# Expert phase: down projection recast as three float32r products of split high and low parts, with new buffers and semaphores

A Trainium2 kernel in raw Bass, reviewed for correctness before it was run.

## The reference

~~~python
import jax, jax.numpy as jnp
from jax import lax
import numpy as np
D_MODEL = 1024
BATCH = 1
SEQ = 2048
DEPTH = 2
N_META = 16
BLOCK = 128
ROPE_THETA = 10000.0
NORM_EPS = 1e-6
NEG_INF = -1e30
A_HEADS = 16
A_KV_HEADS = 2
A_HEAD_DIM = D_MODEL // A_HEADS
A_GROUP = A_HEADS // A_KV_HEADS
A_WINDOW = 128
A_Q_W = A_HEADS * A_HEAD_DIM
A_KV_W = A_KV_HEADS * A_HEAD_DIM
A_QKV = A_Q_W + 2 * A_KV_W
B_HEADS = 16
B_NOPE = 64
B_ROPE = 32
B_V = 64
B_Q_RANK = D_MODEL // 4
B_KV_RANK = D_MODEL // 8
B_IN = B_Q_RANK + B_KV_RANK + B_ROPE
N_GROUPS = 4
EXPERTS_PER_GROUP = 8
N_EXPERTS = N_GROUPS * EXPERTS_PER_GROUP
TOP_K = 2
D_EXPERT = D_MODEL // 4
MOE_BLOCK = 128
N_A_LAYERS = (DEPTH + 1) // 2
N_B_LAYERS = DEPTH // 2
kernel_name = "hybrid_swa_sink_mla_hier_moe_meta"
def rms_norm(x, g):
    xf = x.astype(jnp.float32)
    y = xf * lax.rsqrt(jnp.mean(xf * xf, axis=-1, keepdims=True) + NORM_EPS)
    return (y * g.astype(jnp.float32)).astype(x.dtype)
def rope_tables(length, dim):
    inv_freq = 1.0 / (ROPE_THETA ** (jnp.arange(0, dim, 2, dtype=jnp.float32) / dim))
    ang = jnp.arange(length, dtype=jnp.float32)[:, None] * inv_freq[None, :]
    return jnp.cos(ang), jnp.sin(ang)
def apply_rope(x, cos, sin):
    half = x.shape[-1] // 2
    xf = x.astype(jnp.float32)
    x1, x2 = xf[..., :half], xf[..., half:]
    return jnp.concatenate([x1 * cos - x2 * sin, x2 * cos + x1 * sin], axis=-1).astype(x.dtype)
def sink_softmax(s, sink):
    m = jnp.maximum(jnp.max(s, axis=-1, keepdims=True), sink)
    p = jnp.exp(s - m)
    return p / (jnp.sum(p, axis=-1, keepdims=True) + jnp.exp(sink - m))
def swa_sink_attention(h, w_qkv, b_qkv, sinks, w_o, b_o):
    B, L, _ = h.shape
    n_blk = (L - N_META) // BLOCK
    qkv = h @ w_qkv + b_qkv
    q = qkv[..., :A_Q_W].reshape(B, L, A_KV_HEADS, A_GROUP, A_HEAD_DIM)
    k = qkv[..., A_Q_W:A_Q_W + A_KV_W].reshape(B, L, A_KV_HEADS, A_HEAD_DIM)
    v = qkv[..., A_Q_W + A_KV_W:].reshape(B, L, A_KV_HEADS, A_HEAD_DIM)
    cos, sin = rope_tables(L, A_HEAD_DIM)
    q = apply_rope(q, cos[:, None, None], sin[:, None, None]) * (A_HEAD_DIM ** -0.5)
    k = apply_rope(k, cos[:, None], sin[:, None])
    sink = sinks.astype(jnp.float32).reshape(A_KV_HEADS, A_GROUP, 1, 1)
    qm, km, vm = q[:, :N_META], k[:, :N_META], v[:, :N_META]
    causal_m = jnp.tril(jnp.ones((N_META, N_META), dtype=bool))
    s_m = jnp.einsum('bqkgd,bskd->bkgqs', qm, km).astype(jnp.float32)
    p_m = sink_softmax(jnp.where(causal_m, s_m, NEG_INF), sink).astype(v.dtype)
    o_m = jnp.einsum('bkgqs,bskd->bqkgd', p_m, vm).reshape(B, N_META, A_Q_W)
    qr = q[:, N_META:].reshape(B, n_blk, BLOCK, A_KV_HEADS, A_GROUP, A_HEAD_DIM)
    kr = k[:, N_META:].reshape(B, n_blk, BLOCK, A_KV_HEADS, A_HEAD_DIM)
    vr = v[:, N_META:].reshape(B, n_blk, BLOCK, A_KV_HEADS, A_HEAD_DIM)
    def band(t, t_meta):
        prev = jnp.concatenate([jnp.zeros_like(t[:, :1]), t[:, :-1]], axis=1)
        meta = jnp.broadcast_to(t_meta[:, None], (B, n_blk) + t_meta.shape[1:])
        return jnp.concatenate([meta, prev, t], axis=2)
    kb, vb = band(kr, km), band(vr, vm)
    i = jnp.arange(BLOCK)[:, None]
    j = jnp.arange(BLOCK)[None, :]
    blk = jnp.arange(n_blk)[:, None, None]
    prev_ok = ((BLOCK + i - j) < A_WINDOW)[None] & (blk > 0)
    cur_ok = ((j <= i) & ((i - j) < A_WINDOW))[None]
    mask = jnp.concatenate([
        jnp.ones((n_blk, BLOCK, N_META), dtype=bool),
        jnp.broadcast_to(prev_ok, (n_blk, BLOCK, BLOCK)),
        jnp.broadcast_to(cur_ok, (n_blk, BLOCK, BLOCK))], axis=-1)
    s = jnp.einsum('bnqkgd,bnskd->bnkgqs', qr, kb).astype(jnp.float32)
    p = sink_softmax(jnp.where(mask[:, None, None], s, NEG_INF), sink).astype(v.dtype)
    o_r = jnp.einsum('bnkgqs,bnskd->bnqkgd', p, vb).reshape(B, n_blk * BLOCK, A_Q_W)
    o = jnp.concatenate([o_m, o_r], axis=1)
    return o @ w_o + b_o
def mla_attention(h, w_in, q_norm, kv_norm, w_uq, w_ukv, w_o):
    B, L, _ = h.shape
    n_blk = (L - N_META) // BLOCK
    c = h @ w_in
    c_q = c[..., :B_Q_RANK]
    c_kv = c[..., B_Q_RANK:B_Q_RANK + B_KV_RANK]
    k_pe = c[..., B_Q_RANK + B_KV_RANK:]
    q = (rms_norm(c_q, q_norm) @ w_uq).reshape(B, L, B_HEADS, B_NOPE + B_ROPE)
    kv = (rms_norm(c_kv, kv_norm) @ w_ukv).reshape(B, L, B_HEADS, B_NOPE + B_V)
    q_nope, q_pe = q[..., :B_NOPE], q[..., B_NOPE:]
    k_nope, v = kv[..., :B_NOPE], kv[..., B_NOPE:]
    cos, sin = rope_tables(L, B_ROPE)
    scale = (B_NOPE + B_ROPE) ** -0.5
    q_nope = q_nope * scale
    q_pe = apply_rope(q_pe, cos[:, None], sin[:, None]) * scale
    k_pe = apply_rope(k_pe, cos, sin)
    causal_m = jnp.tril(jnp.ones((N_META, N_META), dtype=bool))
    s_m = (jnp.einsum('bqhd,bshd->bhqs', q_nope[:, :N_META], k_nope[:, :N_META])
           + jnp.einsum('bqhd,bsd->bhqs', q_pe[:, :N_META], k_pe[:, :N_META])).astype(jnp.float32)
    p_m = jax.nn.softmax(jnp.where(causal_m, s_m, NEG_INF), axis=-1).astype(v.dtype)
    o_m = jnp.einsum('bhqs,bshd->bqhd', p_m, v[:, :N_META]).reshape(B, N_META, B_HEADS * B_V)
    qn_blocks = q_nope[:, N_META:].reshape(B, n_blk, BLOCK, B_HEADS, B_NOPE).transpose(1, 0, 2, 3, 4)
    qp_blocks = q_pe[:, N_META:].reshape(B, n_blk, BLOCK, B_HEADS, B_ROPE).transpose(1, 0, 2, 3, 4)
    k_pos = jnp.arange(L)
    def attend_block(args):
        qn, qp, b = args
        q_pos = N_META + b * BLOCK + jnp.arange(BLOCK)
        s = (jnp.einsum('bqhd,bshd->bhqs', qn, k_nope)
             + jnp.einsum('bqhd,bsd->bhqs', qp, k_pe)).astype(jnp.float32)
        s = jnp.where(k_pos[None, :] <= q_pos[:, None], s, NEG_INF)
        p = jax.nn.softmax(s, axis=-1).astype(v.dtype)
        return jnp.einsum('bhqs,bshd->bqhd', p, v)
    o_r = lax.map(attend_block, (qn_blocks, qp_blocks, jnp.arange(n_blk)))
    o_r = o_r.transpose(1, 0, 2, 3, 4).reshape(B, n_blk * BLOCK, B_HEADS * B_V)
    o = jnp.concatenate([o_m, o_r], axis=1)
    return o @ w_o
def hierarchical_moe(h, w_group, b_group, w_router, b_router, w_gate, w_up, w_down):
    B, L, D = h.shape
    T = B * L
    x = h.reshape(T, D)
    g_prob = jax.nn.softmax((x @ w_group).astype(jnp.float32) + b_group.astype(jnp.float32), axis=-1)
    g_p, g_idx = lax.top_k(g_prob, 1)
    e_logits = ((x @ w_router).astype(jnp.float32) + b_router.astype(jnp.float32)).reshape(T, N_GROUPS, EXPERTS_PER_GROUP)
    e_logits = jnp.take_along_axis(e_logits, g_idx[:, :, None], axis=1)[:, 0]
    e_prob = jax.nn.softmax(e_logits, axis=-1)
    e_p, e_idx = lax.top_k(e_prob, TOP_K)
    weights = g_p * e_p / jnp.sum(e_p, axis=-1, keepdims=True)
    expert_ids = g_idx * EXPERTS_PER_GROUP + e_idx
    n_slots = T * TOP_K
    slot_expert = expert_ids.reshape(-1)
    slot_token = jnp.repeat(jnp.arange(T), TOP_K)
    slot_weight = weights.reshape(-1)
    order = jnp.argsort(slot_expert)
    se, st, sw = slot_expert[order], slot_token[order], slot_weight[order]
    counts = jnp.bincount(slot_expert, length=N_EXPERTS)
    starts = jnp.cumsum(counts) - counts
    padded = (counts + MOE_BLOCK - 1) // MOE_BLOCK * MOE_BLOCK
    pends = jnp.cumsum(padded)
    pstarts = pends - padded
    dest = pstarts[se] + jnp.arange(n_slots) - starts[se]
    n_blocks = -(-(n_slots + N_EXPERTS * (MOE_BLOCK - 1)) // MOE_BLOCK)
    buf = jnp.zeros((n_blocks * MOE_BLOCK, D), x.dtype).at[dest].set(x[st])
    block_expert = jnp.minimum(jnp.searchsorted(pends, jnp.arange(n_blocks) * MOE_BLOCK, side='right'), N_EXPERTS - 1)
    def expert_block(args):
        xb, e = args
        return (jax.nn.silu(xb @ w_gate[e]) * (xb @ w_up[e])) @ w_down[e]
    y_buf = lax.map(expert_block, (buf.reshape(n_blocks, MOE_BLOCK, D), block_expert)).reshape(-1, D)
    y = jax.ops.segment_sum(y_buf[dest] * sw[:, None].astype(y_buf.dtype), st, num_segments=T)
    return y.reshape(B, L, D)
def setup_inputs(seed: int = 0) -> dict:
    key = jax.random.key(seed)
    ks = iter(jax.random.split(key, 32))
    f32 = jnp.float32
    def nrm(shape):
        return jax.random.normal(next(ks), shape, f32)
    def dense(shape, fan_in):
        return nrm(shape) * (fan_in ** -0.5)
    def gain(shape):
        return 1.0 + 0.02 * nrm(shape)
    return {
        "x": nrm((BATCH, SEQ, D_MODEL)),
        "meta_tokens": nrm((N_META, D_MODEL)),
        "attn_norm": gain((DEPTH, D_MODEL)),
        "ffn_norm": gain((DEPTH, D_MODEL)),
        "final_norm": gain((D_MODEL,)),
        "a_w_qkv": dense((N_A_LAYERS, D_MODEL, A_QKV), D_MODEL),
        "a_b_qkv": 0.02 * nrm((N_A_LAYERS, A_QKV)),
        "a_sinks": 0.5 * nrm((N_A_LAYERS, A_HEADS)),
        "a_w_o": dense((N_A_LAYERS, A_Q_W, D_MODEL), A_Q_W),
        "a_b_o": 0.02 * nrm((N_A_LAYERS, D_MODEL)),
        "b_w_in": dense((N_B_LAYERS, D_MODEL, B_IN), D_MODEL),
        "b_q_norm": gain((N_B_LAYERS, B_Q_RANK)),
        "b_kv_norm": gain((N_B_LAYERS, B_KV_RANK)),
        "b_w_uq": dense((N_B_LAYERS, B_Q_RANK, B_HEADS * (B_NOPE + B_ROPE)), B_Q_RANK),
        "b_w_ukv": dense((N_B_LAYERS, B_KV_RANK, B_HEADS * (B_NOPE + B_V)), B_KV_RANK),
        "b_w_o": dense((N_B_LAYERS, B_HEADS * B_V, D_MODEL), B_HEADS * B_V),
        "moe_w_group": dense((DEPTH, D_MODEL, N_GROUPS), D_MODEL),
        "moe_b_group": 0.01 * nrm((DEPTH, N_GROUPS)),
        "moe_w_router": dense((DEPTH, D_MODEL, N_EXPERTS), D_MODEL),
        "moe_b_router": 0.01 * nrm((DEPTH, N_EXPERTS)),
        "moe_w_gate": dense((DEPTH, N_EXPERTS, D_MODEL, D_EXPERT), D_MODEL),
        "moe_w_up": dense((DEPTH, N_EXPERTS, D_MODEL, D_EXPERT), D_MODEL),
        "moe_w_down": dense((DEPTH, N_EXPERTS, D_EXPERT, D_MODEL), D_EXPERT),
    }
def reference(x, meta_tokens, attn_norm, ffn_norm, final_norm,
              a_w_qkv, a_b_qkv, a_sinks, a_w_o, a_b_o,
              b_w_in, b_q_norm, b_kv_norm, b_w_uq, b_w_ukv, b_w_o,
              moe_w_group, moe_b_group, moe_w_router, moe_b_router,
              moe_w_gate, moe_w_up, moe_w_down):
    B = x.shape[0]
    meta = jnp.broadcast_to(meta_tokens[None].astype(x.dtype), (B, N_META, D_MODEL))
    h = jnp.concatenate([meta, x], axis=1)
    for i in range(DEPTH):
        hn = rms_norm(h, attn_norm[i])
        if i % 2 == 0:
            j = i // 2
            mix = swa_sink_attention(hn, a_w_qkv[j], a_b_qkv[j], a_sinks[j], a_w_o[j], a_b_o[j])
        else:
            j = i // 2
            mix = mla_attention(hn, b_w_in[j], b_q_norm[j], b_kv_norm[j], b_w_uq[j], b_w_ukv[j], b_w_o[j])
        h = h + mix
        h = h + hierarchical_moe(rms_norm(h, ffn_norm[i]), moe_w_group[i], moe_b_group[i],
                                 moe_w_router[i], moe_b_router[i],
                                 moe_w_gate[i], moe_w_up[i], moe_w_down[i])
    return rms_norm(h, final_norm)[:, N_META:]
_drawn_inputs = setup_inputs
def setup_inputs(seed=0):
    import zlib
    import numpy as np
    out = dict(_drawn_inputs(seed))
    spreads = {}
    factors = {'final_norm': 2.877,
     'a_sinks': 6.854,
     'b_q_norm': 5.696,
     'b_kv_norm': 6.176,
     'moe_b_group': 3.599}
    for name, (base, spread) in spreads.items():
        noise = np.random.default_rng([zlib.crc32(name.encode()), seed]).standard_normal(out[name].shape)
        drawn = base * np.exp(spread * noise) if base else spread * noise
        out[name] = __import__('jax').numpy.asarray(drawn.astype(out[name].dtype))
    for name, factor in factors.items():
        out[name] = (out[name] * factor).astype(out[name].dtype)
    return out
~~~

## The kernel before

This version passed the check below.

Parts that the change does not touch are left out, as marked.

~~~python
import math
from contextlib import ExitStack
import concourse.bass as bass
import numpy as np
from concourse import mybir
F32 = mybir.dt.float32
BF16 = mybir.dt.bfloat16
I32 = mybir.dt.int32
U32 = mybir.dt.uint32
ALU = mybir.AluOpType
ACT = mybir.ActivationFunctionType
AX = mybir.AxisListType
P = 128
D = 1024
DC = D // P
SEQ = 2048
META = 16
NT = 1 + SEQ // P
ROWS = NT * P
EPS = 1e-6
MASKED = -1e30
HEADS, HD = 16, 64
QW, KVW = HEADS * HD, 2 * HD
QKV = QW + 2 * KVW
BAND = META + 2 * P
A_SCALE = HD ** -0.5
QR, KVR, ROPE = D // 4, D // 8, 32
B_IN = QR + KVR + ROPE
QD = HD + ROPE
B_SCALE = QD ** -0.5
KEYS = META + SEQ
GROUPS, PER, EXPERTS = 4, 8, 32
FE = D // 4
FC = FE // P
CAP = 160
OVER = -(-(KEYS - CAP) // P)
STRIDE = CAP + OVER * P
SLOTS = EXPERTS * STRIDE + 2 * P
TC = [(0, P), (P, CAP - P)]
class At:
# ... lines 41 to 54 left out
    @property
    def uses(self):
        return self.c // 2 if self.turn is None else self.turn * (self.unroll // 2) + self.c // 2
    @property
# ... lines 59 to 74 left out
class Space:
# ... lines 76 to 81 left out
    def sb(self, name, shape, dt=F32):
        return self.ctx.enter_context(self.nc.sbuf_tensor(f"{self.tag}_{name}", shape, dt))
    def ps(self, name, shape, dt=F32):
        return self.ctx.enter_context(self.nc.psum_tensor(f"{self.tag}_{name}", shape, dt))
    def sem(self, name):
        self.taken.append(self.nc.alloc_semaphore(f"{self.tag}_{name}"))
# ... lines 88 to 98 left out
def attention_a(nc, io, dram):
    with ExitStack() as ctx:
        s = Space(nc, ctx, "aa")
        NG = 2
        PAIRS = HEADS // 2
        ITEMS = PAIRS + NG
        GI = ITEMS // NG
        GW = [512, 512, QKV - 1024]
# ... lines 107 to 139 left out
        S = s.ps("S", [P, 4, 512])
        O = s.ps("O", [P, 2, 512])
# ... lines 142 to 169 left out
        def item(m):
            g, r = divmod(m, GI)
            return g, (4 * g + r if r < 4 else None)
        def copy_flipped(eng, copy, j, m, done):
            g, p = item(m)
            n = 4 * P if p is not None else P
            eng.wait_ge(flipped, j.count(ITEMS, m + 1))
            if m >= 2 or j.after(1):
                eng.wait_ge(summed, j.count(ITEMS, m - 1))
            copy(pT[:, m % 2, 0:n], mm[:, m % 2, 0:n]).then_inc(done, 1)
        with nc.Block() as block:
            @block.sync
# ... lines 182 to 228 left out
            def _(pool):
# ... lines 230 to 243 left out
                def step(i):
                    if i.back(-1).live():
                        norm(i.back(-1))
                    if i.live():
# ... lines 248 to 255 left out
                        nc.gpsimd.tensor_copy(vband[:, i.slot, 1, :], qkv[:, QW + KVW:QKV])
                        pool.wait_ge(cs_in[i.slot], (i.uses + 1) * 16)
                        cos = cs[:, i.slot, 0:HD].unsqueeze(1).to_broadcast([P, 18, HD])
                        nsin = cs[:, i.slot, HD:HD + HD // 2].unsqueeze(1).to_broadcast([P, 18, HD // 2])
# ... lines 260 to 274 left out
            def _(act):
                def square(i):
                    if i.after(2):
                        act.wait_ge(xn_ready, i.count(1, -1))
                    act.wait_ge(x_in[i.slot], (i.uses + 1) * 16)
                    if i.turn is None and i.c == 0:
                        act.wait_ge(zeroed, 1)
                    nc.scalar.activation(xsq[:, :], x[:, i.slot, :], ACT.Square, accum_out=ssq[:, i.slot:i.slot + 1])
                    act.drain().then_inc(squared, 1)
                def step(i):
                    if i.live():
                        for b in range(2):
                            act.wait_ge(proj_done, i.count(8, 1 + b))
                            nc.scalar.copy(xT[:, 4 * b:4 * b + 4, :].rearrange("p c t -> p (c t)"), mm[:, b, :]).then_inc(act_copied, 1)
                    if i.back(-1).live():
                        square(i.back(-1))
                    j = i.back(1)
                    if j.live():
                        for k in range(ITEMS + 2):
                            if k < PAIRS:
# ... lines 295 to 302 left out
                                if k % 4 == 3:
                                    act.drain()
                                    if g == 1 or j.after(1):
                                        act.wait_ge(flipped, j.count(ITEMS, GI * g))
                                    nc.scalar.copy(pmeta[:, :].rearrange("p (h k) -> p h k", k=META), prob[:, g, :, 0:META]).then_inc(meta_packed, 1)
                            if k >= 2 and k % 2:
                                copy_flipped(act, nc.scalar.copy, j, k - 2, pT_act)
# ... lines 310 to 313 left out
                    if i.live():
                        for b in range(2):
                            act.wait_ge(proj_done, i.count(8, 6 + b))
                            nc.scalar.copy(qT[:, i.slot, 4 * b:4 * b + 4, :].rearrange("p c t -> p (c t)"), mm[:, 1 - b, :]).then_inc(act_copied, 1)
                        act.wait_ge(proj_done, i.count(8, 8))
                        if i.turn is None and i.c == 0:
                            act.wait_ge(zeroed, 1)
                            nc.scalar.copy(kmeta[:, :], mm[:, 1, 0:META])
                        else:
                            nc.scalar.copy(kband[:, i.slot, META:META + P], kband[:, 1 - i.slot, META + P:BAND])
                            nc.scalar.copy(kband[:, i.slot, 0:META], kmeta[:, :])
                        nc.scalar.copy(kband[:, i.slot, META + P:BAND], mm[:, 1, 0:P]).then_inc(act_copied, 1)
                        act.drain().then_inc(k_ready, 1)
                over_steps(act, -1, NT + 1, 4, NT - 1, step)
            @block.vector
            def _(dve):
# ... lines 330 to 337 left out
                def step(i):
# ... lines 339 to 350 left out
                    if j.live():
                        for k in range(ITEMS + 3):
# ... lines 353 to 368 left out
                            if k in (8, 12):
# ... lines 370 to 378 left out
                                if j.after(2):
                                    dve.wait_ge(o_out[j.slot], j.uses * 16)
                                nc.vector.tensor_tensor(
                                    o[:, j.slot, 512 * g:512 * g + 512].rearrange("p (h d) -> p h d", d=HD),
# ... lines 383 to 386 left out
            def _(pe):
                pe.wait_ge(consts, 16 * 6)
                def step(i):
# ... lines 390 to 406 left out
                    if j.live():
                        pe.wait_ge(k_ready, j.count(1, 1))
                        pe.wait_ge(roped, j.count(1, 1))
                        pe.wait_ge(mask_in[j.slot], (j.uses + 1) * 16)
                        if j.turn is None and j.c == 0:
                            pe.wait_ge(vm_ready, 16 * 16)
# ... lines 413 to 466 left out
def project_and_route(nc, io, dram, keep, layer):
    with ExitStack() as ctx:
        s = Space(nc, ctx, f"pr{layer}")
        first = layer == 0
        NL = GROUPS + EXPERTS
# ... lines 472 to 518 left out
        TO = s.ps("TO", [P, 2, 512])
        PR = s.ps("PR", [P, 2, 512])
        TX = s.ps("TX", [P, 2, 512])
        LG = s.ps("LG", [P, 512])
        RK = s.ps("RK", [P, 512])
        consts = s.sem("consts")
        NCONST = 10 if first else 9
        NCLEAR = 4 if first else 1
# ... lines 527 to 553 left out
        with nc.Block() as block:
            @block.sync
            def _(sp):
# ... lines 557 to 575 left out
                def load(i):
# ... lines 577 to 579 left out
                    if i.after(2):
                        sp.wait_ge(h_ready, i.back(2).count(2, 2))
                    if not first:
                        sp.dma_start(res[:, i.slot, :], rows(dram["h"], i)).then_inc(res_in[i.slot], 16)
# ... lines 584 to 587 left out
                def step(i):
# ... lines 589 to 593 left out
                    if j.live():
                        sp.wait_ge(h_ready, j.count(2, 2))
                        sp.dma_start(rows(dram["h"], j), h[:, j.slot, :]).then_inc(h_out[j.slot], 16)
                        sp.wait_ge(xn_ready, j.count(1, 1))
# ... lines 598 to 603 left out
            def _(pool):
# ... lines 605 to 616 left out
                def bias(i):
                    pool.wait_ge(res_in[i.slot], (i.uses + 1) * 16)
                    nc.gpsimd.tensor_tensor(res[:, i.slot, :], res[:, i.slot, :], bo[:, :], ALU.add).then_inc(biased, 1)
                def step(i):
# ... lines 621 to 641 left out
            def _(act):
                act.wait_ge(consts, 16 * NCONST)
                def step(i):
                    n = i.back(-1)
                    if n.live():
                        for b in range(2):
                            act.wait_ge(flipped_o, n.count(2, 1 + b))
                            nc.scalar.copy(oT[:, 4 * b:4 * b + 4, :].rearrange("p c t -> p (c t)"), TO[:, b, :]).then_inc(copied_o, 1)
                    j = i.back(1)
                    if j.live():
                        for b in range(2):
                            act.wait_ge(flipped_x, j.count(2, 1 + b))
                            nc.scalar.copy(xT[:, 4 * b:4 * b + 4, :].rearrange("p c t -> p (c t)"), TX[:, b, :]).then_inc(copied_x, 1)
                    if i.live():
                        act.wait_ge(h_ready, i.count(2, 2))
                        nc.scalar.activation(hsq[:, :], h[:, i.slot, :], ACT.Square, accum_out=ssq[:, i.slot:i.slot + 1])
                        act.drain().then_inc(squared, 1)
# ... lines 659 to 667 left out
            def _(dve):
# ... lines 669 to 716 left out
                def place_tile(j):
                    dve.wait_ge(ranked, j.count(1, 1))
                    if j.after(2):
                        dve.wait_ge(scattered[j.slot], j.uses * 32)
                    about = info[:, tile_at(j), :].rearrange("p a k -> p (a k)")
                    nc.vector.tensor_tensor(place[:, :], RK[:, 0:EXPERTS], run[:, :], ALU.add)
# ... lines 723 to 732 left out
                def step(i):
                    if i.live():
                        for b in range(2):
                            dve.wait_ge(projected, i.count(2, 1 + b))
                            if b == 0:
                                if first:
                                    dve.wait_ge(biased, i.count(1, 1))
                                else:
                                    dve.wait_ge(res_in[i.slot], (i.uses + 1) * 16)
                                if i.after(2):
                                    dve.wait_ge(h_out[i.slot], i.uses * 16)
                            nc.vector.tensor_tensor(h[:, i.slot, 512 * b:512 * b + 512], PR[:, b, :], res[:, i.slot, 512 * b:512 * b + 512],
                                                    ALU.add).then_inc(h_ready, 1)
                    j = i.back(1)
                    if j.live():
                        route(j)
                    if i.live():
                        dve.wait_ge(rstd_ready, i.count(1, 1))
                        dve.wait_ge(h_ready, i.count(2, 2))
                        if i.after(2):
                            dve.wait_ge(xn_out[i.slot], i.uses * 16)
                        nc.vector.scalar_tensor_tensor(out=xn[:, i.slot, :], in0=h[:, i.slot, :], scalar=rstd[:, i.slot:i.slot + 1],
                                                       in1=gain[:, :], op0=ALU.mult, op1=ALU.mult).then_inc(xn_ready, 1)
# ... lines 756 to 767 left out
            def _(pe):
                pe.wait_ge(consts, 16 * NCONST)
                def step(i):
                    if i.live():
                        for b in range(2):
                            pe.wait_ge(copied_o, i.count(2, 2))
                            if i.after(1):
                                pe.wait_ge(h_ready, i.back(1).count(2, 1 + b))
                            for c in range(DC):
                                last = nc.tensor.matmul(PR[:, b, :], oT[:, c, :], wo[:, c, 512 * b:512 * b + 512],
# ... lines 778 to 787 left out
                    if n.live():
                        pe.wait_ge(o_in[n.slot], (n.uses + 1) * 16)
                        for b in range(2):
                            if n.after(1):
                                pe.wait_ge(copied_o, i.count(2, 1 + b))
                            for c in range(4 * b, 4 * b + 4):
                                last = nc.tensor.transpose(TO[:, b, P * (c % 4):P * (c % 4) + P], o[:, n.slot, P * c:P * c + P], ident[:, :])
                            last.then_inc(flipped_o, 1)
                    j = i.back(1)
                    if j.live():
                        pe.wait_ge(xn_ready, j.count(1, 1))
                        for b in range(2):
                            if j.after(1):
                                pe.wait_ge(copied_x, j.back(1).count(2, 1 + b))
                            for c in range(4 * b, 4 * b + 4):
                                last = nc.tensor.transpose(TX[:, b, P * (c % 4):P * (c % 4) + P], xn[:, j.slot, P * c:P * c + P], ident[:, :])
                            last.then_inc(flipped_x, 1)
                        pe.wait_ge(copied_x, j.count(2, 2))
                        if j.after(1):
                            pe.wait_ge(emaxed, j.count(1, 0))
                        for c in range(DC):
                            last = nc.tensor.matmul(LG[:, 0:NL], xT[:, c, :], wr[:, c, :], start=(c == 0), stop=(c == DC - 1))
                        last.then_inc(scored, 1)
                over_steps(pe, -1, 2 + NT, 4, NT - 1, step)
def experts(nc, io, dram, keep, layer):
    with ExitStack() as ctx:
        s = Space(nc, ctx, f"ex{layer}")
        XB = [(0, 3), (3, 6), (6, 8)]
        ident = s.sb("ident", [P, P])
        wg = s.sb("wg", [P, 2, DC, FE])
        wu = s.sb("wu", [P, 2, DC, FE])
        wd = s.sb("wd", [P, 2, FC, D])
        slot = s.sb("slot", [P, 4, 2, 2], I32)
        prow = s.sb("prow", [P, 4, 2], I32)
        x = s.sb("x", [P, 2, 2, D])
        xT = s.sb("xT", [P, 2, DC, CAP])
        act_g = s.sb("act_g", [P, 2, FC, CAP])
        hT = s.sb("hT", [P, 2, FC, CAP])
        y = s.sb("y", [P, 2, 2, D])
        T = s.ps("T", [P, 2, 512])
        G = s.ps("G", [P, 2, 512])
        U = s.ps("U", [P, 2, 512])
        Y = s.ps("Y", [P, 2, 512])
        consts = s.sem("consts")
        held = s.sem("held")
        slot_in = s.sems("slot_in", 4)
        listed = s.sem("listed")
        gu_in = s.sems("gu_in", 2)
        d_in = s.sems("d_in", 2)
        x_in = s.sems("x_in", 2)
        flipped = s.sem("flipped")
        x_act = s.sem("x_act")
        x_dve = s.sem("x_dve")
        gated = s.sem("gated")
        silued = s.sem("silued")
        h_ready = s.sem("h_ready")
        downed = s.sem("downed")
        y_act = s.sem("y_act")
        y_dve = s.sem("y_dve")
        y_out = s.sems("y_out", 2)
        slots = dram["slot"][0:EXPERTS * STRIDE, :].rearrange("(e r) a -> e r a", r=STRIDE)
        def pick(t, e):
            return t[e.c] if e.turn is None else t[bass.ds(e.n, 1)].rearrange("a p n -> (a p) n")
        with nc.Block() as block:
            @block.sync
            def _(sp):
                sp.dma_start(ident[:, :], io["ident"]).then_inc(consts, 16)
                def slots_of(e):
                    if e.after(4):
                        sp.wait_ge(listed, e.back(4).count(1, 1))
                    for t, (lo, n) in enumerate(TC):
                        sp.dma_start(slot[0:n, e.slot4, t, :], pick(slots[:, lo:lo + n, :], e)).then_inc(slot_in[e.slot4], 16)
                def step(e):
                    if e.c == 0:
                        slots_of(e)
                        slots_of(e.back(-1))
                    if e.back(-2).live(EXPERTS):
                        slots_of(e.back(-2))
                    if e.live(EXPERTS):
                        if e.after(2):
                            sp.wait_ge(gated, e.back(2).count(1, 1))
                        sp.dma_start(wg[:, e.slot, :, :].rearrange("p c f -> p (c f)"),
                                     pick(io["moe_w_gate"][layer].rearrange("e (p c) f -> e p (c f)", c=DC), e)).then_inc(gu_in[e.slot], 16)
                        sp.dma_start(wu[:, e.slot, :, :].rearrange("p c f -> p (c f)"),
                                     pick(io["moe_w_up"][layer].rearrange("e (p c) f -> e p (c f)", c=DC), e)).then_inc(gu_in[e.slot], 16)
                    f = e.back(1)
                    if f.live(EXPERTS):
                        if f.after(2):
                            sp.wait_ge(downed, f.back(2).count(4, 4))
                        sp.dma_start(wd[:, f.slot, :, :].rearrange("p c f -> p (c f)"),
                                     pick(io["moe_w_down"][layer].rearrange("e (p c) f -> e p (c f)", c=FC), f)).then_inc(d_in[f.slot], 16)
                over_steps(sp, 0, 1 + EXPERTS, 6, EXPERTS - 2, step, unroll=4)
            @block.gpsimd
            def _(pool):
                nc.gpsimd.memset(prow[:, :, :], 2 * ROWS)
                pool.drain()
                def gather(e):
                    pool.wait_ge(slot_in[e.slot4], (e.uses4 + 1) * 32)
                    if e.after(2):
                        pool.wait_ge(flipped, e.back(2).count(3, 3))
                    if e.after(4):
                        pool.wait_ge(y_out[e.slot], e.back(2).uses * 32)
                    pool.sem_inc(held, 1)
                    for t, (lo, n) in enumerate(TC):
                        pool.indirect_dma_start(x[0:n, e.slot, t, :], None, dram["xn"],
                                                bass.IndirectOffsetOnAxis(ap=slot[0:n, e.slot4, t, 0:1], axis=0)).then_inc(x_in[e.slot], 16)
                    for t, (lo, n) in enumerate(TC):
                        nc.gpsimd.tensor_copy(prow[0:n, e.slot4, t:t + 1], slot[0:n, e.slot4, t, 1:2])
                    pool.wait_ge(x_in[e.slot], (e.uses + 1) * 32)
                    pool.sem_inc(held, 1)
                    pool.drain().then_inc(listed, 1)
                def step(e):
                    if e.c == 0:
                        gather(e)
                    if e.back(-1).live(EXPERTS):
                        gather(e.back(-1))
                    f = e.back(2)
                    if f.live(EXPERTS):
                        pool.wait_ge(y_act, f.count(2, 2))
                        pool.wait_ge(y_dve, f.count(2, 2))
                        pool.sem_inc(held, 1)
                        for t, (lo, n) in enumerate(TC):
                            pool.indirect_dma_start(dram["y"], bass.IndirectOffsetOnAxis(ap=prow[0:n, f.slot4, t:t + 1], axis=0),
                                                    y[0:n, f.slot, t, :], None, bounds_check=2 * ROWS - 1, oob_is_err=False).then_inc(y_out[f.slot], 16)
                over_steps(pool, 0, 2 + EXPERTS, 6, EXPERTS - 2, step, unroll=4)
                for b in range(2):
                    pool.wait_ge(y_out[b], 32 * (EXPERTS // 2))
            @block.scalar
            def _(act):
                def step(e):
                    if e.live(EXPERTS):
                        for b in (0, 2):
                            lo, hi = XB[b]
                            act.wait_ge(flipped, e.count(3, b + 1))
                            nc.scalar.copy(xT[:, e.slot, lo:hi, :].rearrange("p c t -> p (c t)"), T[:, (b % 2 + e.c) % 2, 0:CAP * (hi - lo)]).then_inc(x_act, 1)
                    f = e.back(1)
                    if f.live(EXPERTS):
                        act.wait_ge(gated, f.count(1, 1))
                        if f.after(2):
                            act.wait_ge(h_ready, f.back(2).count(1, 1))
                        nc.scalar.activation(act_g[:, f.slot, :, :].rearrange("p c t -> p (c t)"), G[:, f.slot, 0:FC * CAP], ACT.Silu).then_inc(silued, 1)
                    g = e.back(2)
                    if g.live(EXPERTS):
                        if g.after(2):
                            act.wait_ge(y_out[g.slot], g.uses * 32)
                        for t, (lo, n) in enumerate(TC):
                            act.wait_ge(downed, g.count(4, 2 * t + 1))
                            nc.scalar.copy(y[0:n, g.slot, t, 0:512], Y[0:n, 0, :]).then_inc(y_act, 1)
                over_steps(act, 0, 2 + EXPERTS, 4, EXPERTS, step, unroll=4)
            @block.vector
            def _(dve):
                def step(e):
                    if e.live(EXPERTS):
                        lo, hi = XB[1]
                        dve.wait_ge(flipped, e.count(3, 2))
                        nc.vector.tensor_copy(xT[:, e.slot, lo:hi, :].rearrange("p c t -> p (c t)"), T[:, (1 + e.c) % 2, 0:CAP * (hi - lo)]).then_inc(x_dve, 1)
                    f = e.back(1)
                    if f.live(EXPERTS):
                        dve.wait_ge(silued, f.count(1, 1))
                        if f.after(2):
                            dve.wait_ge(downed, f.back(2).count(4, 4))
                        nc.vector.tensor_tensor(hT[:, f.slot, :, :].rearrange("p c t -> p (c t)"), act_g[:, f.slot, :, :].rearrange("p c t -> p (c t)"),
                                                U[:, f.slot, 0:FC * CAP], ALU.mult).then_inc(h_ready, 1)
                    g = e.back(2)
                    if g.live(EXPERTS):
                        if g.after(2):
                            dve.wait_ge(y_out[g.slot], g.uses * 32)
                        for t, (lo, n) in enumerate(TC):
                            dve.wait_ge(downed, g.count(4, 2 * t + 2))
                            nc.vector.tensor_copy(y[0:n, g.slot, t, 512:D], Y[0:n, 1, :]).then_inc(y_dve, 1)
                over_steps(dve, 0, 2 + EXPERTS, 4, EXPERTS, step, unroll=4)
            @block.tensor
            def _(pe):
                pe.wait_ge(consts, 16)
                def step(e):
                    if e.live(EXPERTS):
                        pe.wait_ge(x_in[e.slot], (e.uses + 1) * 32)
                        for b, (lo, hi) in enumerate(XB):
                            if b == 0 and e.after(1):
                                pe.wait_ge(x_dve, e.count(1, 0))
                            if b == 1 and e.after(1):
                                pe.wait_ge(x_act, e.count(2, 0))
                            if b == 2:
                                pe.wait_ge(x_act, e.count(2, 1))
                            for c in range(lo, hi):
                                for t, (at, n) in enumerate(TC):
                                    xc = x[0:n, e.slot, t, :].rearrange("p (q c) -> p c q", c=DC)[:, c, :]
                                    last = nc.tensor.transpose(T[:, (b + e.c) % 2, CAP * (c - lo) + at:CAP * (c - lo) + at + n], xc, ident[0:n, 0:n])
                            last.then_inc(flipped, 1)
                    f = e.back(1)
                    if f.live(EXPERTS):
                        pe.wait_ge(gu_in[f.slot], (f.uses + 1) * 32)
                        pe.wait_ge(x_act, f.count(2, 2))
                        pe.wait_ge(x_dve, f.count(1, 1))
                        if f.after(2):
                            pe.wait_ge(h_ready, f.back(2).count(1, 1))
                        for w, out in ((wg, G), (wu, U)):
                            for k in range(FC):
                                for c in range(DC):
                                    wk = w[:, f.slot, c, :].rearrange("p (q k) -> p k q", k=FC)[:, k, :]
                                    last = nc.tensor.matmul(out[:, f.slot, CAP * k:CAP * k + CAP], wk, xT[:, f.slot, c, :],
                                                            start=(c == 0), stop=(c == DC - 1))
                        last.then_inc(gated, 1)
                    g = e.back(2)
                    if g.live(EXPERTS):
                        pe.wait_ge(d_in[g.slot], (g.uses + 1) * 16)
                        pe.wait_ge(h_ready, g.count(1, 1))
                        for t, (lo, n) in enumerate(TC):
                            for b in range(2):
                                if t == 1 or g.after(1):
                                    pe.wait_ge(y_dve if b else y_act, g.count(2, t))
                                for k in range(FC):
                                    last = nc.tensor.matmul(Y[0:n, b, :], hT[:, g.slot, k, lo:lo + n], wd[:, g.slot, k, 512 * b:512 * b + 512],
                                                            start=(k == 0), stop=(k == FC - 1))
                                last.then_inc(downed, 1)
                over_steps(pe, 0, 2 + EXPERTS, 4, EXPERTS, step, unroll=4)
def combine_and_project_b(nc, io, dram, keep):
    with ExitStack() as ctx:
        s = Space(nc, ctx, "pb")
        win = s.sb("win", [P, DC, B_IN])
        wuq = s.sb("wuq", [P, QR // P, HEADS * QD])
        wuk = s.sb("wuk", [P, HEADS * HD])
        wuv = s.sb("wuv", [P, HEADS * HD])
        gain = s.sb("gain", [P, D])
        gq = s.sb("gq", [P, QR])
        gkv = s.sb("gkv", [P, KVR])
        ident = s.sb("ident", [P, P])
        half = s.sb("half", [P, 2])
        h = s.sb("h", [P, 2, D])
        y = s.sb("y", [P, 2, 2, D])
        cs = s.sb("cs", [P, 4, 2 * ROPE])
        hsq = s.sb("hsq", [P, D])
        ssq = s.sb("ssq", [P, 2])
        rstd = s.sb("rstd", [P, 2])
        xn = s.sb("xn", [P, D])
        xT = s.sb("xT", [P, DC, P])
        c = s.sb("c", [P, 2, B_IN])
        cssq = s.sb("cssq", [P, 2, 2])
        crstd = s.sb("crstd", [P, 2, 2])
        cn = s.sb("cn", [P, 2, QR + KVR])
        kpe = s.sb("kpe", [P, 2, ROPE])
# ... lines 1029 to 1036 left out
        B = s.ps("B", [P, 8, 512])
# ... lines 1038 to 1063 left out
        NCONST = 8
# ... lines 1065 to 1068 left out
        with nc.Block() as block:
            @block.sync
            def _(sp):
# ... lines 1072 to 1080 left out
                def load(i):
                    if i.after(2):
                        sp.wait_ge(xn_ready, i.back(2).count(1, 1))
                        sp.wait_ge(h_out[i.slot], i.uses * 16)
                    sp.dma_start(h[:, i.slot, :], rows(dram["h"], i)).then_inc(h_in[i.slot], 16)
                    sp.dma_start(y[:, i.slot, :, :].rearrange("p k d -> p (k d)"),
# ... lines 1087 to 1173 left out
            def _(act):
                act.wait_ge(consts, 16 * NCONST)
                def step(i):
                    if i.live():
                        act.wait_ge(flipped, i.count(2, 1))
                        nc.scalar.copy(xT[:, 0:4, :].rearrange("p c t -> p (c t)"), B[:, 0, :]).then_inc(x_act, 1)
                    h_next = i.back(-1)
                    if h_next.live():
# ... lines 1182 to 1184 left out
                    if i.live():
                        act.wait_ge(latent, i.count(1, 1))
                        if i.after(2):
                            act.wait_ge(cn_ready, i.back(2).count(1, 1))
                            act.wait_ge(kpe_ready, i.back(2).count(1, 1))
                        nc.scalar.copy(c[:, i.slot, :], B[:, 2, 0:B_IN]).then_inc(c_ready, 1)
                        act.drain()
                        nc.scalar.activation(hsq[:, 0:QR], c[:, i.slot, 0:QR], ACT.Square, accum_out=cssq[:, i.slot, 0:1])
# ... lines 1193 to 1195 left out
                    if j.live():
                        act.wait_ge(kp, j.count(2, 1))
                        if j.after(2):
                            act.wait_ge(k_out[j.slot], j.uses * 48)
                        nc.scalar.copy(kT[:, j.slot, 0:4, :].rearrange("p c t -> p (c t)"), B[:, 4, :]).then_inc(k_act, 1)
                        act.wait_ge(vp, j.count(2, 1))
                        if j.after(2):
                            act.wait_ge(v_out[j.slot], j.uses * 16)
                        nc.scalar.copy(v[:, j.slot, 0:512], B[:, 6, :]).then_inc(v_act, 1)
                        for a in (0, 2):
                            act.wait_ge(qp, j.count(3, a + 1))
                            nc.scalar.copy(q[:, j.slot, 512 * a:512 * a + 512], B[:, a, :]).then_inc(q_act, 1)
                    k = i.back(2)
                    if k.live():
                        for a in (0, 2):
                            act.wait_ge(qflipped, k.count(4, a + 1))
                            if a == 0 and k.after(2):
                                act.wait_ge(q_out[k.slot], k.uses * 16)
                            nc.scalar.copy(qT[:, k.slot, 4 * a:4 * a + 4, :].rearrange("p c t -> p (c t)"), B[0:QD, 3 + a, :]).then_inc(qT_act, 1)
                over_steps(act, -1, 2 + NT, 4, NT - 1, step, unroll=4)
            @block.vector
            def _(dve):
                dve.wait_ge(consts, 16 * NCONST)
                def normalise(i):
                    dve.wait_ge(h_in[i.slot], (i.uses + 1) * 16)
                    dve.wait_ge(y_in[i.slot], (i.uses + 1) * 16)
                    for k in range(2):
                        w = keep["weights"][:, :, k][:, tile_at(i)]
# ... lines 1224 to 1233 left out
                def step(i):
# ... lines 1235 to 1240 left out
                    if j.live():
                        dve.wait_ge(cflipped, j.count(1, 1))
                        nc.vector.tensor_copy(cT[:, :, :].rearrange("p c t -> p (c t)"), B[:, 3, 0:3 * P])
                        if j.after(2):
                            dve.wait_ge(k_out[j.slot], j.uses * 48)
                        nc.vector.tensor_copy(kpeT[:, j.slot, :], B[0:ROPE, 3, 3 * P:4 * P])
                        dve.drain().then_inc(cT_ready, 1)
# ... lines 1248 to 1250 left out
                        if j.after(2):
                            dve.wait_ge(v_out[j.slot], j.uses * 16)
                        nc.vector.tensor_copy(v[:, j.slot, 512:D], B[:, 7, :]).then_inc(v_dve, 1)
                        dve.wait_ge(qp, j.count(3, 2))
# ... lines 1255 to 1265 left out
                    if k.live():
                        for a in (1, 3):
                            dve.wait_ge(qflipped, k.count(4, a + 1))
                            if a == 1 and k.after(2):
                                dve.wait_ge(q_out[k.slot], k.uses * 16)
                            nc.vector.tensor_copy(qT[:, k.slot, 4 * a:4 * a + 4, :].rearrange("p c t -> p (c t)"), B[0:QD, 3 + a, :]).then_inc(qT_dve, 1)
                over_steps(dve, -1, 2 + NT, 4, NT - 1, step, unroll=4)
# ... lines 1273 to 1341 left out
def attention_b(nc, io, dram):
    PAIRS = HEADS // 2
    CK = 4
    NC = 1 + NT // CK
# ... lines 1346 to 1353 left out
    NU = len(units)
    pair_units = [(hs, *u) for hs in range(2) for u in units]
    PU = 2 * NU
    chunks_of = [sum(u[0] == t for u in units) for t in range(NT)]
    with ExitStack() as ctx:
# ... lines 1359 to 1378 left out
        S = s.ps("S", [P, 3, 512])
        PT = s.ps("PT", [P, 3, 512])
        O = s.ps("O", [P, 2, 512])
        consts = s.sem("consts")
        NCONST = 5
# ... lines 1384 to 1407 left out
        with nc.Block() as block:
# ... lines 1409 to 1459 left out
            def weigh_at():
                return {NU + 8: 0, PU + 2: 1}
            def copy_flipped(eng, copy, pair, u, done):
                hs, t, c, lo, n, pieces = pair_units[u]
                eng.wait_ge(flipped, pair.count(PU, u + 1))
# ... lines 1465 to 1596 left out
def expert_block(nc, io, dram, layer, e, start):
    with ExitStack() as ctx:
# ... lines 1599 to 1609 left out
        T = s.ps("T", [P, 2, 512])
        G = s.ps("G", [P, 512])
        U = s.ps("U", [P, 512])
        Y = s.ps("Y", [P, 2, 512])
# ... lines 1614 to 1618 left out
        with nc.Block() as block:
            @block.sync
            def _(sp):
# ... lines 1622 to 1626 left out
                sp.dma_start(wd[:, :, :].rearrange("p c f -> p (c f)"),
                             of_expert(io["moe_w_down"][layer].rearrange("e (p c) f -> e p (c f)", c=FC))).then_inc(d_in, 16)
            @block.gpsimd
            def _(pool):
# ... lines 1631 to 1633 left out
                pool.indirect_dma_start(dram["y"], bass.IndirectOffsetOnAxis(ap=slot[:, 1:2], axis=0), y[:, :], None,
                                        bounds_check=2 * ROWS - 1, oob_is_err=False).then_inc(y_out, 16)
                pool.wait_ge(y_out, 16)
            @block.scalar
            def _(act):
                for b in range(2):
                    act.wait_ge(flipped, b + 1)
                    nc.scalar.copy(xT[:, 4 * b:4 * b + 4, :].rearrange("p c t -> p (c t)"), T[:, b, :]).then_inc(copied, 1)
                act.wait_ge(gated, 1)
                nc.scalar.activation(act_g[:, :, :].rearrange("p c t -> p (c t)"), G[:, 0:FC * P], ACT.Silu).then_inc(silued, 1)
# ... lines 1644 to 1675 left out
def finish(nc, io, dram, keep, out):
    with ExitStack() as ctx:
# ... lines 1678 to 1695 left out
        NB = NT - 1
# ... lines 1697 to 1760 left out
def program(nc, io, out):
    dram = {}
    def scratch(name, shape, dt=F32):
        dram[name] = nc.dram_tensor(f"scratch_{name}", shape, dt, kind="Internal").ap()
# ... lines 1765 to 1786 left out
INPUTS = ["x", "meta_tokens", "attn_norm", "ffn_norm", "final_norm", "a_w_qkv", "a_b_qkv", "a_sinks", "a_w_o", "a_b_o",
          "b_w_in", "b_q_norm", "b_kv_norm", "b_w_uq", "b_w_ukv", "b_w_o", "moe_w_group", "moe_b_group",
          "moe_w_router", "moe_b_router", "moe_w_gate", "moe_w_up", "moe_w_down"]
def shape_constants():
# ... lines 1791 to 1811 left out
    return {
# ... lines 1813 to 1819 left out
        "iota": np.tile(np.arange(EXPERTS, dtype=np.float32), (P, 1)),
        "base": np.tile(np.arange(EXPERTS, dtype=np.float32) * STRIDE, (P, 1)),
        "info": info,
    }
def kernel(**inputs):
# ... lines 1825 to 1831 left out
    io = {k[3:]: nc.dram_tensor(k, a.shape, mybir.dt.from_np(a.dtype), kind="ExternalInput").ap() for k, a in arrays.items()}
    out = nc.dram_tensor("out", (1, SEQ, D), F32, kind="ExternalOutput").ap()
# ... lines 1834 to 1837 left out
~~~

## The change

The change replaces the fp32 down projection of each expert with three float32r matmuls, hi·hi + hi·lo + lo·hi, to keep nearly fp32 accuracy at a cheaper matmul rate. ScalarE rounds the loaded down weights into `wd_hi` and VectorE subtracts to get `wd_lo`. VectorE splits the gated activations into `h_hi` and `h_lo` in the same way. The token axis is zero-padded to two full blocks of 128, so that every float32r matmul uses the whole array width, and the raw `wd` slot is released to the next load as soon as the split is done.

~~~diff
--- before.py
+++ after.py
@@ -3,8 +3,9 @@
 import concourse.bass as bass
 import numpy as np
 from concourse import mybir
 F32 = mybir.dt.float32
+F32R = mybir.dt.float32r
 BF16 = mybir.dt.bfloat16
 I32 = mybir.dt.int32
 U32 = mybir.dt.uint32
 ALU = mybir.AluOpType
@@ -815,15 +816,17 @@
         XB = [(0, 3), (3, 6), (6, 8)]
         ident = s.sb("ident", [P, P])
         wg = s.sb("wg", [P, 2, DC, FE])
         wu = s.sb("wu", [P, 2, DC, FE])
-        wd = s.sb("wd", [P, 2, FC, D])
+        wd = s.sb("wd", [P, 2, FC * D])
+        wd_hi, wd_lo = s.sb("wd_hi", [P, FC, D], F32R), s.sb("wd_lo", [P, FC, D], F32R)
         slot = s.sb("slot", [P, 4, 2, 2], I32)
         prow = s.sb("prow", [P, 4, 2], I32)
         x = s.sb("x", [P, 2, 2, D])
         xT = s.sb("xT", [P, 2, DC, CAP])
         act_g = s.sb("act_g", [P, 2, FC, CAP])
-        hT = s.sb("hT", [P, 2, FC, CAP])
+        h = s.sb("h", [P, FC, CAP])
+        h_hi, h_lo = s.sb("h_hi", [P, 2, FC, 2 * P], F32R), s.sb("h_lo", [P, 2, FC, 2 * P], F32R)
         y = s.sb("y", [P, 2, 2, D])
         T = s.ps("T", [P, 2, 512])
         G = s.ps("G", [P, 2, 512])
         U = s.ps("U", [P, 2, 512])
@@ -840,8 +843,9 @@
         x_dve = s.sem("x_dve")
         gated = s.sem("gated")
         silued = s.sem("silued")
         h_ready = s.sem("h_ready")
+        d_high, d_split = s.sem("d_high"), s.sem("d_split")
         downed = s.sem("downed")
         y_act = s.sem("y_act")
         y_dve = s.sem("y_dve")
         y_out = s.sems("y_out", 2)
@@ -872,10 +876,10 @@
                                      pick(io["moe_w_up"][layer].rearrange("e (p c) f -> e p (c f)", c=DC), e)).then_inc(gu_in[e.slot], 16)
                     f = e.back(1)
                     if f.live(EXPERTS):
                         if f.after(2):
-                            sp.wait_ge(downed, f.back(2).count(4, 4))
-                        sp.dma_start(wd[:, f.slot, :, :].rearrange("p c f -> p (c f)"),
+                            sp.wait_ge(d_split, f.back(2).count(1, 1))
+                        sp.dma_start(wd[:, f.slot, :],
                                      pick(io["moe_w_down"][layer].rearrange("e (p c) f -> e p (c f)", c=FC), f)).then_inc(d_in[f.slot], 16)
                 over_steps(sp, 0, 1 + EXPERTS, 6, EXPERTS - 2, step, unroll=4)
             @block.gpsimd
             def _(pool):
@@ -919,15 +923,19 @@
                         for b in (0, 2):
                             lo, hi = XB[b]
                             act.wait_ge(flipped, e.count(3, b + 1))
                             nc.scalar.copy(xT[:, e.slot, lo:hi, :].rearrange("p c t -> p (c t)"), T[:, (b % 2 + e.c) % 2, 0:CAP * (hi - lo)]).then_inc(x_act, 1)
-                    f = e.back(1)
+                    f, g = e.back(1), e.back(2)
+                    if g.live(EXPERTS):
+                        act.wait_ge(d_in[g.slot], (g.uses + 1) * 16)
+                        if g.after(1):
+                            act.wait_ge(downed, g.back(1).count(4, 4))
+                        nc.scalar.copy(wd_hi[:, :, :].rearrange("p c f -> p (c f)"), wd[:, g.slot, :]).then_inc(d_high, 1)
                     if f.live(EXPERTS):
                         act.wait_ge(gated, f.count(1, 1))
                         if f.after(2):
                             act.wait_ge(h_ready, f.back(2).count(1, 1))
                         nc.scalar.activation(act_g[:, f.slot, :, :].rearrange("p c t -> p (c t)"), G[:, f.slot, 0:FC * CAP], ACT.Silu).then_inc(silued, 1)
-                    g = e.back(2)
                     if g.live(EXPERTS):
                         if g.after(2):
                             act.wait_ge(y_out[g.slot], g.uses * 32)
                         for t, (lo, n) in enumerate(TC):
@@ -935,21 +943,32 @@
                             nc.scalar.copy(y[0:n, g.slot, t, 0:512], Y[0:n, 0, :]).then_inc(y_act, 1)
                 over_steps(act, 0, 2 + EXPERTS, 4, EXPERTS, step, unroll=4)
             @block.vector
             def _(dve):
+                nc.vector.memset(h_hi[:, :, :, :].rearrange("p a c t -> p (a c t)").bitcast(F32), 0.0)
+                nc.vector.memset(h_lo[:, :, :, :].rearrange("p a c t -> p (a c t)").bitcast(F32), 0.0)
+                dve.drain()
+                def low_part(low, whole, high):
+                    return nc.vector.tensor_tensor(low, whole, high.bitcast(F32), ALU.subtract)
                 def step(e):
                     if e.live(EXPERTS):
                         lo, hi = XB[1]
                         dve.wait_ge(flipped, e.count(3, 2))
                         nc.vector.tensor_copy(xT[:, e.slot, lo:hi, :].rearrange("p c t -> p (c t)"), T[:, (1 + e.c) % 2, 0:CAP * (hi - lo)]).then_inc(x_dve, 1)
-                    f = e.back(1)
+                    f, g = e.back(1), e.back(2)
+                    if g.live(EXPERTS):
+                        dve.wait_ge(d_high, g.count(1, 1))
+                        low_part(wd_lo[:, :, :].rearrange("p c f -> p (c f)"), wd[:, g.slot, :], wd_hi[:, :, :].rearrange("p c f -> p (c f)")).then_inc(d_split, 1)
                     if f.live(EXPERTS):
                         dve.wait_ge(silued, f.count(1, 1))
+                        nc.vector.tensor_tensor(h[:, :, :].rearrange("p c t -> p (c t)"), act_g[:, f.slot, :, :].rearrange("p c t -> p (c t)"),
+                                                U[:, f.slot, 0:FC * CAP], ALU.mult)
+                        dve.drain()
                         if f.after(2):
                             dve.wait_ge(downed, f.back(2).count(4, 4))
-                        nc.vector.tensor_tensor(hT[:, f.slot, :, :].rearrange("p c t -> p (c t)"), act_g[:, f.slot, :, :].rearrange("p c t -> p (c t)"),
-                                                U[:, f.slot, 0:FC * CAP], ALU.mult).then_inc(h_ready, 1)
-                    g = e.back(2)
+                        nc.vector.tensor_copy(h_hi[:, f.slot, :, 0:CAP], h[:, :, :])
+                        dve.drain()
+                        low_part(h_lo[:, f.slot, :, 0:CAP], h[:, :, :], h_hi[:, f.slot, :, 0:CAP]).then_inc(h_ready, 1)
                     if g.live(EXPERTS):
                         if g.after(2):
                             dve.wait_ge(y_out[g.slot], g.uses * 32)
                         for t, (lo, n) in enumerate(TC):
@@ -989,17 +1008,20 @@
                                                             start=(c == 0), stop=(c == DC - 1))
                         last.then_inc(gated, 1)
                     g = e.back(2)
                     if g.live(EXPERTS):
-                        pe.wait_ge(d_in[g.slot], (g.uses + 1) * 16)
+                        pe.wait_ge(d_split, g.count(1, 1))
                         pe.wait_ge(h_ready, g.count(1, 1))
-                        for t, (lo, n) in enumerate(TC):
+                        for t in range(len(TC)):
                             for b in range(2):
                                 if t == 1 or g.after(1):
                                     pe.wait_ge(y_dve if b else y_act, g.count(2, t))
                                 for k in range(FC):
-                                    last = nc.tensor.matmul(Y[0:n, b, :], hT[:, g.slot, k, lo:lo + n], wd[:, g.slot, k, 512 * b:512 * b + 512],
-                                                            start=(k == 0), stop=(k == FC - 1))
+                                    hi, lo = h_hi[:, g.slot, k, P * t:P * t + P], h_lo[:, g.slot, k, P * t:P * t + P]
+                                    w = slice(512 * b, 512 * b + 512)
+                                    nc.tensor.matmul(Y[:, b, :], hi, wd_hi[:, k, w], start=(k == 0), stop=False)
+                                    nc.tensor.matmul(Y[:, b, :], hi, wd_lo[:, k, w], start=False, stop=False)
+                                    last = nc.tensor.matmul(Y[:, b, :], lo, wd_hi[:, k, w], start=False, stop=(k == FC - 1))
                                 last.then_inc(downed, 1)
                 over_steps(pe, 0, 2 + EXPERTS, 4, EXPERTS, step, unroll=4)
 def combine_and_project_b(nc, io, dram, keep):
     with ExitStack() as ctx:
~~~

## The check

The check is the build for the chip, then a run in the instruction-level simulator with its race detector on. The run must end, and the outputs must be finite and agree with the reference within bounds. The ways it can end:

A. it passes
B. a data race: two accesses to the same memory (SBUF, PSUM or DRAM) that nothing orders, a PSUM bank conflict among them
C. a semaphore race: a wait that different increments can meet, or an increment or clear that is not ordered with a wait and can change what the wait sees
D. deadlock or hang: instructions wait on each other for ever, whether the build finds the cycle, the simulator stops, or the run times out
E. NaN or inf turns up in an output or on the way
F. wrong values: finite, but they differ from the reference by more than the check allows
G. a read of memory that was never written or still holds another tile's data, or an access out of bounds
H. the build refuses the kernel: no space, an operand or instruction that the hardware rules do not allow, or a check of the builder such as low-precision accumulation
I. the chip stops the program with an error

## The review, before the run

Notation: at step e, f = e-1 and g = e-2.

**`wd` (two slots).** SP writes it, and ScalarE and VectorE read it. ScalarE waits `d_in[g.slot], (g.uses + 1) * 16`. VectorE has no `d_in` wait, but it waits `d_high, g.count(1, 1)`, which ScalarE raises after its own wait and copy. SP reloads after `d_split, f.back(2).count(1, 1)`. That increment follows VectorE's read, which follows ScalarE's copy, so both readers are covered. Each `d_in` semaphore has one DMA in flight, so no wait can be met by another load's increments.

**`wd_hi`, `wd_lo` (single).** PE reads them for g-1 until `downed` reaches 4(g-1)+4 = 4g. ScalarE waits exactly that: `downed, g.back(1).count(4, 4)`. VectorE's overwrite of `wd_lo` comes after `d_high`, hence after the same point. PE waits `d_split` g+1 before reading, which implies `d_high`. At g = 0 the `after(1)` guard drops the wait, and nothing has been read yet.

**`h_hi`, `h_lo` (two slots).** VectorE rewrites slot f after `downed, f.back(2).count(4, 4)`. PE reads after `h_ready`, which sits on the last write (`h_lo`). The `h_hi` copy is drained before that. The opening memsets are also drained, so columns 160–255 are zero, and PE reaches them only after `h_ready`.

**`h` (single).** The write, the high copy and the subtraction are separated by `dve.drain()`. The next trip's write follows the earlier read on the same in-order engine. The later `y_dve` increment also passes through PE to the next `flipped` wait. `act_g` and `U` are still released by `h_ready`.

**Deadlock.** PE's down part at step e needs `d_split`(e-2) from VectorE step e. That needs `d_high`(e-2) from ScalarE step e, which needs `downed`(e-3) from PE step e-1 and the load issued at SP step e-1. That SP step needs `listed`(e-3), `gated`(e-3) and `d_split`(e-4). PE issues transposes and gate/up before its down part, so `flipped` and `gated` of a step do not depend on the new waits of that same step. At the tail, SP step 32 loads wd(31) and ScalarE step 33 consumes it. No cycle was found.

**Counts.** `d_high` and `d_split` rise once per expert to 32. `downed` still rises 4 per expert, because only `last` of the three-product chain carries it.

**PSUM.** Each (t, b) group makes six matmuls into one bank, with `start` only on the first and `stop` only on the last. PE waits `y_act` or `y_dve` at 2g+t before reusing the bank. For t = 1 all 128 rows are written and only 32 are read. Per the Trainium skill's PSUM page, float32r forces the full column group; the 128-column stationary slice fits that.

**Shapes and space.** 512 output columns fill one bank. The operands of both subtractions match: [128, 2048], and [128, 2, 160]. Buffers in this phase come to roughly 120 KiB per partition, below the about 208 KiB usable that the skill's SBUF page gives. `hi`, `lo` and `w` are rebound only after their earlier uses.

**Numerics.** The high part is rounded on write, and the low part is the exact remainder, rounded once. The dropped lo·lo term is second order. If float32r keeps around 12 significant bits, the error is near fp32 level.

**Least trusted: the float32r rules of the build.** This is the kernel's first use of the type. The matmul operands are declared `F32R` and receive their data from ScalarE and VectorE outputs of that type, with no raw reinterpretation of fp32 data. The exception is the padding, written with `.bitcast(F32), 0.0`. A verifier that demands a rounding producer for every writer of a float32r operand could object to those memsets. Zero is exact in either type, so a value-based rule would not. No shown code line closes this suspicion.

Chances: A 0.65, B 0.05, C 0.02, D 0.03, E 0.01, F 0.04, G 0.01, H 0.18, I 0.01.

Forecast: A

## The result

The version failed with a data race.

~~~text
RaceCondition: Single-core race (core 0)
WRITE(ex0_h) without proper synchronization with prior op READ(ex0_h) which is DVE instruction #1116, but this WRITE is only synchronized with DVE instructions through #1115.
Prior Instruction I-5334 : DVE TensorTensor out=[dt.float32r@ex0_h_lo_set:[[1024, 128], [256, 2], [1, 160]]] in=[dt.float32@ex0_h_set:[[320, 128], [1, 320]], dt.float32@ex0_h_hi_set:[[1024, 128], [256, 2], [1, 160]]] op=AluOpType.subtract  update:S[ex0_h_ready]++1
Current Instruction I-5340 : DVE TensorTensor wait:S[ex0_silued]>=2 out=[dt.float32@ex0_h_set:[[320, 128], [1, 320]]] in=[dt.float32@ex0_act_g_set+320:[[640, 128], [1, 320]], dt.float32@ex0_U_set+512:[[1024, 128], [1, 320]]] op=AluOpType.mult 
~~~

## The repair

A later version passed the same check. Against the failing version:

~~~diff
--- before.py
+++ after.py
@@ -953,18 +953,20 @@
                     if e.live(EXPERTS):
                         lo, hi = XB[1]
                         dve.wait_ge(flipped, e.count(3, 2))
                         nc.vector.tensor_copy(xT[:, e.slot, lo:hi, :].rearrange("p c t -> p (c t)"), T[:, (1 + e.c) % 2, 0:CAP * (hi - lo)]).then_inc(x_dve, 1)
                     f, g = e.back(1), e.back(2)
                     if g.live(EXPERTS):
                         dve.wait_ge(d_high, g.count(1, 1))
                         low_part(wd_lo[:, :, :].rearrange("p c f -> p (c f)"), wd[:, g.slot, :], wd_hi[:, :, :].rearrange("p c f -> p (c f)")).then_inc(d_split, 1)
                     if f.live(EXPERTS):
+                        if f.after(1):
+                            dve.wait_ge(h_ready, f.count(1, 0))
                         dve.wait_ge(silued, f.count(1, 1))
                         nc.vector.tensor_tensor(h[:, :, :].rearrange("p c t -> p (c t)"), act_g[:, f.slot, :, :].rearrange("p c t -> p (c t)"),
                                                 U[:, f.slot, 0:FC * CAP], ALU.mult)
                         dve.drain()
                         if f.after(2):
                             dve.wait_ge(downed, f.back(2).count(4, 4))
                         nc.vector.tensor_copy(h_hi[:, f.slot, :, 0:CAP], h[:, :, :])
                         dve.drain()
                         low_part(h_lo[:, f.slot, :, 0:CAP], h[:, :, :], h_hi[:, f.slot, :, 0:CAP]).then_inc(h_ready, 1)
~~~

## Why

The fault lies in `h`, the new staging buffer. It is declared with one copy, `h = s.sb("h", [P, FC, CAP])`, and every trip reuses it. Only VectorE touches it:

1. the `ALU.mult` product writes `h`, then `dve.drain()`;
2. `nc.vector.tensor_copy(h_hi[:, f.slot, :, 0:CAP], h[:, :, :])` reads it, then `dve.drain()`;
3. `low_part(h_lo[:, f.slot, :, 0:CAP], h[:, :, :], h_hi[:, f.slot, :, 0:CAP]).then_inc(h_ready, 1)` reads it again, with no drain after it.

The third access is left open. The next trip's product overwrites `h`, and on the first pair of trips VectorE waits before it on nothing that follows from that subtraction's completion.

The trips in the message can be counted. The writer waits `silued` >= 2, and `f.count(1, 1)` is 2 for expert 1. Its operands `ex0_act_g_set+320` and `ex0_U_set+512` are slot 1. So the write belongs to step e = 2, f = 1. The prior read writes `ex0_h_lo_set` with no offset, which is slot 0: step e = 1, f = 0.

These are the waits between the two:

- **Step 1, after the subtraction.** g = -1 is not live, so there is no output copy, no `y_dve` increment and no `downed` wait.
- **`flipped` at step 2.** PE's transposes for e = 2 wait `x_in`, `x_act` and `x_dve` >= 2. The `x_dve` count was raised by step 1's xT copy, which precedes the subtraction.
- **`d_high` >= 1.** ScalarE's copy adds only a `d_in` wait to the `flipped` waits before it, because `g.after(1)` is false.
- **`silued` >= 2.** ScalarE waits `gated`, and PE's gate and up products wait `gu_in`, `x_act` and `x_dve` >= 2. The `h_ready` waits of these two parts stand under `f.after(2)`, which is false here; PE's other one, `h_ready, g.count(1, 1)`, comes only after it has issued the gate and up products.

None of these leads back to `h_ready` = 1. The last known point on VectorE is therefore its own `dve.drain()` just before the subtraction. That fits "only synchronized with DVE instructions through #1115", the subtraction being #1116 and a drain standing directly before it.

From step 2 on there is an indirect route. The t = 0 output copy, issued after the subtraction, raises `y_dve`. PE waits for it before its t = 1 products, and its next transposes raise `flipped`. If completion of that copy vouches for every earlier VectorE instruction, later pairs are ordered. The tool's word "through" suggests such a prefix, but no run shown settles it. The `h_ready` waits that PE and ScalarE have passed before `gated` and `silued` of expert f reach only f - 1, one expert too old.

The repair adds two lines before the product:

`if f.after(1):`
`dve.wait_ge(h_ready, f.count(1, 0))`

For f = 1 the value is 1, raised by f = 0's subtraction itself. In general it is f, and `h_ready` rises once per expert, from that subtraction alone. Every overwrite now follows the completion of the last read, so this is a real ordering edge and a cure, on every trip. The guard leaves out the first expert, which has no predecessor. The wait cannot close a cycle, because the instruction it waits for stands earlier on the same engine. The diff changes nothing else.

The existing wait on `downed` of `f.back(2)` protects `h_hi` and `h_lo` from PE. It stands after the product, so it has no part in this fault. The float32r types, padding and three-product chain are also unconnected: they are unchanged in the version that passed.

## On a chip

Harm on a chip is unproven and looks unlikely: two other VectorE instructions, the xT copy and the `wd_lo` subtraction, stand between the read and the overwrite. The Trainium skill's page "VectorE: DVE Perf Modes" measures stale data for a same-engine read-after-write without a semaphore, and finds that one intervening VectorE instruction removes it. It measures no write after a read, so the objection shown is the checker's, and the missing order is real in the code.

## The review in hindsight

The review looked at the right buffer and closed it with two sentences: "The next trip's write follows the earlier read on the same in-order engine. The later `y_dve` increment also passes through PE to the next `flipped` wait."

The first sentence treats issue order as completion order. The code itself argues against that: it places `dve.drain()` after the product and after the high copy, and nothing after the subtraction.

The second sentence was not tried on the first trips. At step 1, g = -1, so `if g.live(EXPERTS):` skips the output copies and no `y_dve` increment exists. Tracing step 2 by numbers would have shown `flipped` resting on `x_dve` >= 2, `silued` >= 2 resting on `gated`, and the `h_ready` waits of the SiLU and of the gate and up products switched off by `f.after(2)`. The route holds at best from step 2 on, which is one pair too late.

The review named the float32r rules of the build as the least trusted place and gave H 0.18 against B 0.05. The build accepted the kernel, and the repaired version passed with the same memsets and operand types.

## What to carry to other kernels

When a change adds a single-copy scratch buffer used by one engine only, check the last read of one trip against the first write of the next. A drain between the steps inside a trip does not cover the read that follows the last drain. An ordering route through other engines must be traced on the first trips, where stages that are not yet live raise no increments and `after(n)` guards drop waits. A wait on the semaphore that the last reader itself raises, at the count of that read, orders the two directly; check that no other instruction raises that semaphore and that a guard drops the wait only where there is no earlier read.
